# A change to a kernel

A Trainium2 kernel in raw Bass. Each change is traced through the code before it is run; then its result is given, and at the end why.

## The inputs

From the reference program:

~~~python
D_MODEL = 1024
BATCH = 1
SEQ = 256
DEPTH = 2
HEAD_DIM = 64
N_Q_HEADS = 8
N_KV_HEADS = 2
GQA_GROUP = N_Q_HEADS // N_KV_HEADS
ATTN_WIDTH = N_Q_HEADS * HEAD_DIM
KV_WIDTH = N_KV_HEADS * HEAD_DIM
N_CONV_GROUPS = 8
CONV_WIDTH = N_CONV_GROUPS * HEAD_DIM
MIX_WIDTH = ATTN_WIDTH + CONV_WIDTH
CONV_K = 3
WINDOW = 128
BLOCK = 128
D_FF = 2816
NORM_EPS = 1e-6
Q_END = ATTN_WIDTH
K_END = Q_END + KV_WIDTH
V_END = K_END + KV_WIDTH
CB_END = V_END + CONV_WIDTH
CC_END = CB_END + CONV_WIDTH
CH_END = CC_END + CONV_WIDTH
IN_WIDTH = CH_END
DEPTH_2 = 1
N_META = 16
GRID_W = 64
EPS = 1e-6
MLA_HEADS = 8
MLA_NOPE = 128
MLA_ROPE = 64
MLA_V = 128
MLA_Q_RANK = 256
MLA_KV_RANK = 256
MLA_WIDTH = MLA_HEADS * MLA_V
ROPE_BASE = 10000.0
Q_BLOCK = 128
NA_HEADS = 16
NA_HEAD_DIM = 64
NA_WIDTH = NA_HEADS * NA_HEAD_DIM
NA_WIN_R = 8
NA_WIN_C = 16
D_INNER = MLA_WIDTH + NA_WIDTH
IN_SIZES = (MLA_Q_RANK, MLA_KV_RANK, MLA_ROPE, MLA_WIDTH, NA_WIDTH, NA_WIDTH, NA_WIDTH, NA_WIDTH)
def setup_inputs(seed=0):
    out = dict(first_inputs(seed))
    for name, value in second_inputs(seed + 1).items():
        if name != "x":
            out[name + "_2"] = value
    return out
def setup_inputs(seed=0):
    import zlib
    import numpy as np
    out = dict(_drawn_inputs(seed))
    spreads = {}
    factors = {'attn_sink': 4.513,
     'norm_w_2': 6.012,
     'q_lat_norm_w_2': 8.0,
     'kv_lat_norm_w_2': 8.0,
     'mla_qn_w_2': 8.0,
     'mla_qpe_w_2': 8.0,
     'mla_kn_w_2': 8.0,
     'mla_kpe_w_2': 8.0,
     'na_q_norm_w_2': 8.0,
     'na_k_norm_w_2': 8.0,
     'na_meta_bias_2': 3.65}
    for name, (base, spread) in spreads.items():
        noise = np.random.default_rng([zlib.crc32(name.encode()), seed]).standard_normal(out[name].shape)
        drawn = base * np.exp(spread * noise) if base else spread * noise
        out[name] = jnp.asarray(drawn.astype(out[name].dtype))
    for name, factor in factors.items():
        out[name] = (out[name] * factor).astype(out[name].dtype)
    return out
~~~

## The kernel

This version passes the check below. Parts that the changes do not touch are left out, as marked.

~~~python
from contextlib import ExitStack
import numpy as np
import concourse.bass as bass
from concourse import mybir
F32 = mybir.dt.float32
F32R = mybir.dt.float32r
ACT = mybir.ActivationFunctionType
ALU = mybir.AluOpType
AX_X = mybir.AxisListType.X
P = 128
D = 1024
KT = D // P
T = 256
META = 16
TM = T + META
LAYERS = 2
FF = 2816
FT = FF // P
EPS = 1e-6
MASKED = -1e30
HEADS, HD, BLK = 8, 64, 128
QT = HEADS * HD // P
CT = 4
MH, MN, MR = 8, 128, 64
NH = 16
GW, WR, WC = 64, 4, 16
RELR, RELC = 15, 31
SLOTS = 4
PRIME = 1
LEAD = SLOTS - 1
# ... lines 31 to 39 left out
        self.pieces, self.start, self.before, self.w8, self.cols = pieces, start, before, w8, cols
# ... lines 41 to 45 left out
    phases, before, w8 = {}, [0] * SLOTS, 0
# ... lines 47 to 51 left out
        before = [b + u for b, u in zip(before, slot_uses(pieces, start))]
# ... lines 53 to 56 left out
MLA_PIECES = 2 + 1 + 2 + 2 + 2 + 2 + 1 + 8
NA_PIECES = 24
FILL = 8 + 8
FILL0 = MLA_PIECES + NA_PIECES
SECOND = FILL0 + FILL + 8
def mla_outputs():
    outs, piece = [], 0
# ... lines 64 to 73 left out
    outs = [("naq", j, base + j) for j in range(8)]
# ... lines 75 to 78 left out
LAG = 1
NORM_WIDTH = {"kv": 256, "kpe": 64, "ql": 256, "kn": 128, "qn": 128, "qpe": 64, "naq": 64, "nak": 64}
TOKENS = {"kv": TM, "kpe": TM, "ql": T, "kn": TM, "qn": T, "qpe": T, "naq": T, "nak": TM, "gate": T}
G_NORM = 0
G_CONV = G_NORM + 8 * KT
G_SINK = G_CONV + LAYERS * CT * 3
G_HEAD = G_SINK + LAYERS * HEADS
HEAD_GAIN = {"kv": 0, "ql": 2, "kn": 4, "qn": 5, "kpe": 6, "qpe": 7, "naq": 8, "nak": 9}
SMALL = G_HEAD + 10
def build(nc, xT, metaT, w8, wd, small, mats, btab, rope, colmask, metabias, relbias, out):
    with ExitStack() as ctx:
        def sem(name):
            return ctx.enter_context(nc.semaphore(name))
        def sb(name, shape, dt=F32, stack=ctx):
            return stack.enter_context(nc.sbuf_tensor(name, shape, dt))
        x = sb("x_res", [P, KT, TM])
# ... lines 95 to 102 stand in the diff
        g32 = sb("gated_32", [P, 2, T])
# ... lines 104 to 113 stand in the diff
        rop = sb("rope_sb", [P, 2, TM])
        cmask = sb("colmask_sb", [P, GW])
        metab = sb("metabias_sb", [P, NH, META])
        mx = sb("row_max", [P, 2 * NH])
        nm = sb("neg_max", [P, 2 * NH])
        sums = sb("row_sums", [P, 2 * NH])
# ... lines 120 to 125 stand in the diff
            glo = sb("g_lo", [P, FT, T], F32R, first)
            bt = sb("btab_sb", [P, HEADS, 3 * BLK], F32, first)
            q32 = sb("q_32", [P, QT, T], F32, first)
            k32 = sb("k_32", [P, T], F32, first)
            v32 = sb("v_32", [P, 2, P], F32, first)
            cc32 = sb("conv_c", [P, T], F32, first)
            u = sb("conv_u", [P, T + 2], F32, first)
            ya = sb("conv_ya", [P, T], F32, first)
# ... lines 134 to 139 stand in the diff
            kn = sb("k_heads", [P, 8, TM], F32, second)
            qn = sb("q_heads", [P, 8, T], F32, second)
            qp = sb("q_rope", [P, MH // 2, T], F32, second)
# ... lines 143 to 150 stand in the diff
        raw_full = [sem(f"raw_full{s}") for s in range(SLOTS)]
        hi_ready = [sem(f"hi_ready{s}") for s in range(SLOTS)]
        lo_ready = [sem(f"lo_ready{s}") for s in range(SLOTS)]
        w_used = [sem(f"w_used{s}") for s in range(SLOTS)]
# ... lines 155 to 161 stand in the diff
        ln_done, rstd_done = sem("ln_done"), sem("rstd_done")
        h32_done, h_hi, h_lo = sem("h32_done"), sem("h_hi_done"), sem("h_lo_done")
        x_ready = [sem(f"x_ready{p}") for p in range(2)]
        gate_scaled = [sem(f"gate_scaled{p}") for p in range(2)]
        up_scaled = [sem(f"up_scaled{p}") for p in range(2)]
        silu_done = [sem(f"silu_done{p}") for p in range(2)]
        g_mul = [sem(f"g_mul{p}") for p in range(2)]
        g_hi = [sem(f"g_hi_done{p}") for p in range(2)]
        g_lo = [sem(f"g_lo_done{p}") for p in range(2)]
        qkv_done = sem("qkv_done")
        rs2_done = sem("rs2_done")
        vt_done, v_done = sem("vt_done"), sem("v_done")
        cc_done, u_done, y_step = sem("cc_done"), sem("u_done"), sem("y_step")
        m_done, mix_hi, mix_lo = sem("m_done"), sem("mix_hi"), sem("mix_lo")
        sc_done, s_add, mx_done, nm_done = sem("sc_done"), sem("s_add"), sem("mx_done"), sem("nm_done")
# ... lines 177 to 186 stand in the diff
        fill_taken = sem("fill_taken")
        y_done, y_hi, y_lo = sem("y_done"), sem("y_hi_done"), sem("y_lo_done")
        res_done, stored = sem("res_done"), sem("stored")
# ... lines 190 to 192 left out
            return layer * LAYER_USES[ph.slot(i)] + lap + (ph.uses(i) + PRIME)
        def uses0(n):
# ... lines 195 to 208 stand in the diff
            for s in raw_full:
                sp.sem_inc(s, 16 * PRIME)
            for p in range(2):
                half = slice(p * KT // 2, (p + 1) * KT // 2)
                sp.dma_start(x[:, half, 0:T], xT[:, half]).then_inc(x_loaded[p], 16)
            def load(src, cols, slot, count):
                sp.wait_ge(lo_ready[slot], count - 1)
                sp.dma_start(raw[:, slot, 0:cols], src).then_inc(raw_full[slot], 16)
# ... lines 217 to 242 left out
        @block.gpsimd
        def _(pool):
# ... lines 245 to 252 stand in the diff
                    if k == 0:
                        pool.tensor_copy(acc[:, 0:n], sq[:, 0, 0:n]).then_inc(acc_step, 1)
# ... lines 255 to 267 left out
            for l in range(LAYERS):
                add_squares(3 * l + 1)
                for jj in range(CT):
# ... lines 271 to 275 left out
                    for n, at in enumerate((ya, yb, yc)):
                        pool.tensor_scalar(at[:], u[:, 2 - n:T + 2 - n], tap[2 - n], None, ALU.mult).then_inc(y_step, 1)
                    pool.wait_ge(y_step, c * 6 + (3 + PRIME))
                    pool.tensor_tensor(yb[:], yb[:], yc[:], ALU.add).then_inc(y_step, 1)
                    pool.wait_ge(y_step, c * 6 + (4 + PRIME))
                    pool.tensor_tensor(ya[:], ya[:], yb[:], ALU.add).then_inc(y_step, 1)
                    pool.wait_ge(y_step, c * 6 + (5 + PRIME))
                    pool.tensor_tensor(ya[:], ya[:], rs[:, 0, 0:T], ALU.mult).then_inc(y_step, 1)
                add_squares(3 * l + 2)
# ... lines 285 to 301 stand in the diff
                act.sem_inc(s, PRIME)
            act.dma_start(sml[:], small).then_inc(g_loaded, 16)
            def split(slot, cols, count):
                act.wait_ge(raw_full[slot], count * 16)
                act.wait_ge(w_used[slot], count - 1)
                act.activation(whi[:, slot, 0:cols], raw[:, slot, 0:cols], ACT.Copy).then_inc(hi_ready[slot], 1)
# ... lines 308 to 449 left out
            def split2(piece):
                if piece < SECOND:
                    split(piece % SLOTS, PT8, uses2(piece))
            def gate_tanh(j, b):
                if 2 <= j < 8:
                    act.wait_ge(silu_all, j - 1)
                elif j >= 10:
                    act.wait_ge(fill_taken, j - 9)
# ... lines 458 to 464 stand in the diff
                    for piece in pieces[0:1]:
                        split2(piece + LEAD)
# ... lines 467 to 473 left out
                    if g is not None and outs[st["groups"][g][0]][0] in latw:
                        for i in st["groups"][g]:
# ... lines 476 to 479 left out
                            act.activation(yhi[:, off + k * wid:off + (k + 1) * wid], h32[:, c, 0:wid],
                                           ACT.Copy).then_inc(h_hi, 1)
                    i = n - LAG
                    g = st["done_at"].get(i)
                    if g is not None:
                        members = st["groups"][g]
                        kind = outs[members[0]][0]
                        m = st["normed"][members[-1]]
                        act.wait_ge(sq_used[m % 2], 3 * (m % 2) + m // 2 + 1)
# ... lines 489 to 531 stand in the diff
        def _(dve):
            for s in (*lo_ready, *gate_scaled, *up_scaled, *g_mul, *x_ready, s_add, o_done, cc_done, u_done, m_done):
# ... lines 534 to 637 left out
            def denominators(n, a, b, add_sink):
                dve.wait_ge(exp_done, n + 1)
                src = sums
                if add_sink:
                    dve.tensor_tensor(den[:, a:b], sums[:, a:b], es[:, a:b], ALU.add).then_inc(den_done, 1)
                    dve.wait_ge(den_done, n + 1)
                    src = den
                dve.reciprocal(rec[:, a:b], src[:, a:b]).then_inc(rec_done, 1)
# ... lines 646 to 726 left out
            for k in range(KT):
                dve.scalar_tensor_tensor(out=x[:, k, 0:T], in0=x[:, k, 0:T], scalar=sml[:, 6 * KT + k:6 * KT + k + 1],
# ... lines 729 to 735 stand in the diff
            def normed_dst(kind, k, c):
                if kind in latw:
                    return h32[:, c, 0:TOKENS[kind]]
                if kind in ("kpe", "qpe"):
                    return S[:, c % 2, 0:TOKENS[kind]]
                return {"kn": kn, "nak": kn, "qn": qn, "naq": qn}[kind][:, k, :]
            def silu(count, j, gate, taken):
# ... lines 743 to 759 stand in the diff
                    pieces = st["pieces"].get(n, [])
                    for piece in pieces[0:1]:
                        split2(piece + LEAD)
                    i = n - LAG - 2
                    if i in st["ropes"]:
                        c, nt = st["ropes"][i], TOKENS[outs[i][0]]
                        dst = kp[:] if outs[i][0] == "kpe" else qp[:, outs[i][1], :]
# ... lines 767 to 785 left out
                    if g is not None:
                        dve.wait_ge(rstd_done, 8 + g + 1)
                        for i in st["groups"][g]:
# ... lines 789 to 792 left out
                            gain = G_HEAD + HEAD_GAIN[kind] + (k if kind in latw else 0)
# ... lines 794 to 797 left out
                            ins.then_inc(pj_taken, 1)
                    i = n - LAG
                    if 0 <= i < len(outs):
# ... lines 801 to 885 stand in the diff
            for s in w_used:
                pe.sem_inc(s, PRIME)
            def product(o, slot, t, xh, xl, first, last, n=P):
                h, lo = whi[:, slot, t * P:(t + 1) * P], wlo[:, slot, t * P:(t + 1) * P]
                pe.matmul(o, h, xh, start=first, stop=False)
                pe.matmul(o, h, xl, start=False, stop=False)
                return pe.matmul(o, lo, xh, start=False, stop=last)
# ... lines 893 to 1012 left out
            def wout(l, q):
# ... lines 1014 to 1022 left out
                a.then_inc(w_used[s0], 1)
                b.then_inc(w_used[s1], 1)
                for o in range(2, KT):
                    slot = PHASES["wout"].slot(o)
                    pe.wait_ge(lo_ready[slot], uses("wout", o, l))
                    pe.wait_ge(x_ready[o % 2], q * 4 + (o // 2 + PRIME - 4))
                    for k in range(KT):
# ... lines 1030 to 1036 stand in the diff
                qkv(l, l * 3 + 1)
                conv(l)
                wout(l, l * 3 + 2)
# ... lines 1040 to 1046 left out
            def begin(piece):
                pe.wait_ge(lo_ready[piece % SLOTS], uses2(piece))
            def run(outs, n):
# ... lines 1050 to 1067 left out
                elif kind in ("kn", "qn", "qpe"):
# ... lines 1069 to 1073 left out
                    for i in range(2):
                        c = src + i * wid
                        mm = product(o[:, 0:TOKENS[kind]], slot, 2 * (k % 4) + i, yhi[:, c:c + wid],
                                     ylo[:, c:c + wid], i == 0, i == 1)
                elif kind == "uv":
                    tt = k % 3
                    if tt == 0:
# ... lines 1081 to 1089 stand in the diff
                        mm = pe.matmul(o[:], yhi[:, c:c + P], wl, start=False, stop=i == 1)
                else:
                    tt = k % 3
# ... lines 1093 to 1099 stand in the diff
                            pe.matmul(b[:], hlo[:, c:c + P], wh, start=False, stop=False)
                            mm = pe.matmul(b[:], hhi[:, c:c + P], wl, start=False, stop=kp_ == 3 and i == 1)
                        return mm
                    if tt == 0:
                        for kp_ in range(3):
                            begin(piece - 3 + kp_)
                            for tile in range(3):
                                mm = values(kp_, tile)
# ... lines 1108 to 1111 left out
            def sums_of(outs, st, n):
                g = st["done_at"].get(n)
                if g is not None:
# ... lines 1115 to 1118 left out
                    for a, i in enumerate(st["groups"][g]):
                        m = st["normed"][i]
                        sum_squares(m % 2, 32 + m // 2 + 1, a == 0, i == st["groups"][g][-1], TOKENS[kind],
# ... lines 1122 to 1134 stand in the diff
                        c, nt = st["ropes"][i], TOKENS[outs[i][0]]
                        pe.wait_ge(pj_taken, st["n0"] + i + 1)
                        if c >= 1:
# ... lines 1138 to 1207 stand in the diff
                    mm = product(o, slot, k, yhi[:, y], ylo[:, y], k == 0, k == KT - 1)
                mm.then_inc(w_used[slot], 1)
# ... lines 1210 to 1230 stand in the diff
                    mm = product(bank[o][:, 0:T], slot, k, yhi[:, y], ylo[:, y], k == 0, k == KT - 1)
                    if k == KT - 1:
                        mm.then_inc(w_used[slot], 1)
            for o in range(2, 8):
                piece = FILL0 + FILL + o
# ... lines 1236 to 1242 stand in the diff
    return n + 1 == len(outs) or outs[n + 1][2] != outs[n][2]
def mid_outputs(outs, n):
    before = 0 if outs is MLA else sum(not ends_piece(MLA, i) for i in range(len(MLA)))
# ... lines 1246 to 1249 left out
    for n, (kind, k, piece) in enumerate(outs):
        st["pieces"][n] = list(range(seen, piece + 1))
        seen = piece + 1
        if kind in NORM_WIDTH:
# ... lines 1254 to 1263 left out
MLA, NA = mla_outputs(), na_outputs()
ST_MLA = structure(MLA, 0, 0, 0, 0)
ST_NA = structure(NA, len(MLA), len(ST_MLA["groups"]), len(ST_MLA["normed"]), MLA_PIECES)
MLA_SCALE = float(np.float32((MN + MR) ** -0.5))
# ... lines 1268 to 1307 left out
    qlat, kvlat, kpe, gmla, naq, nak, nav, gna = (w[:, cut[i]:cut[i + 1]] for i in range(8))
# ... lines 1309 to 1315 left out
    for n, (kind, _, _) in enumerate(MLA):
# ... lines 1317 to 1351 left out
    bias = a["na_rel_bias_2"][0].reshape(NH, -1)
    at = [((np.arange(6)[None, :, None] + 5 - half) * RELC + WC - 1 + c[None, None, :] - c[:, None, None])
          for half in range(2)]
    rel = bias[:, np.concatenate(at, 0)]
# ... lines 1356 to 1370 left out
~~~

## The check

Each version is built for the chip and then run in the instruction-level simulator with its race detector on. The run must end, and the outputs must be finite and agree with the reference within bounds. A version can fail by a data race, a semaphore race, a deadlock, NaN or inf, wrong values, a read of memory that it has not written, or a refusal by the build. The simulator fills memory that was never written with NaN and refuses most reads of bytes that still belong to an earlier tile.

## Change 1, to the kernel above

~~~diff
--- before.py
+++ after.py
@@ -95,8 +95,8 @@
         raw = sb("w_raw", [P, SLOTS, PTD])
         whi = sb("w_hi", [P, SLOTS, PTD], F32R)
         wlo = sb("w_lo", [P, SLOTS, PTD], F32R)
-        hhi = sb("h_hi", [P, KT * TM + P - META], F32R)
-        hlo = sb("h_lo", [P, KT * TM + P - META], F32R)
+        hhi = sb("h_hi", [P, KT * TM], F32R)
+        hlo = sb("h_lo", [P, KT * TM], F32R)
         sq = sb("squares", [P, 2, TM])
         h32 = sb("h_32", [P, 4, TM])
         sg = sb("silu_gate", [P, 2, T])
@@ -104,10 +104,11 @@
         lnv = sb("ln_mean", [P, 2, TM])
         acc = lnv[:, 1]
         rs = sb("rstd", [P, 2, TM])
-        S = sb("scores_sb", [P, 2, 3 * BLK])
-        Pr = sb("probs", [P, 2, 3 * BLK])
-        PT = sb("probs_T", [P, 2, 3 * BLK])
-        O32 = sb("attn_out", [P, 2, D])
+        s_all = sb("scores_sb", [P, 4 * TM])
+        pr_all = sb("probs", [P, 4 * TM])
+        PT = sb("probs_T", [P, 4, 3 * BLK])
+        S, Pr = (a[:, 0:6 * BLK].rearrange("p (s c) -> p s c", s=2) for a in (s_all, pr_all))
+        S4, Pr4 = (a[:].rearrange("p (s c) -> p s c", s=4) for a in (s_all, pr_all))
         sml = sb("small_sb", [P, SMALL])
         mat = sb("mats_sb", [P, 3, P])
         ones = sb("ones_sb", [P, P])
@@ -120,6 +121,7 @@
         es = sb("sink_terms", [P, 2 * HEADS])
         den = sb("denominators", [P, 2 * NH])
         rec = sb("reciprocals", [P, 2 * NH])
+        vmask = sb("meta_rows", [P, 1])
         ident, ones64, rot = mat[:, 0, :], mat[:, 1, :], mat[:, 2, :]
         with ExitStack() as first:
             ghi = sb("g_hi", [P, FT, T], F32R, first)
@@ -134,6 +136,7 @@
             yb = sb("conv_yb", [P, T], F32, first)
             yc = sb("conv_yc", [P, T], F32, first)
             m32 = sb("mix_32", [P, 2, T], F32, first)
+            O32 = sb("attn_out", [P, 2, D // 2], F32, first)
         with ExitStack() as second:
             yhi = sb("y_hi", [P, 16 * T], F32R, second)
             ylo = sb("y_lo", [P, 16 * T], F32R, second)
@@ -143,8 +146,9 @@
             V = sb("v_heads", [P, 3, D], F32, second)
             kp = sb("k_rope", [P, TM], F32, second)
             sgate = sb("silu_all", [P, 8, T], F32, second)
-            rel = sb("rel_bias", [P, 2, 6, GW], F32, second)
-        QL0 = 2 * TM + P - META
+            rel = sb("rel_bias", [P, 4, TM], F32, second)
+        QL0 = 2 * TM
+        KEYS = (0, BLK, TM - BLK)
         latw = {"kv": (0, TM), "ql": (QL0, T)}
         bank = [ctx.enter_context(nc.psum_tensor(f"bank{i}", [P, 512], F32)) for i in range(8)]
         SCORE, TRANS, OUT, SUM = 4, (5, 7), (6, 1), 7
@@ -155,7 +159,7 @@
         x_loaded = [sem(f"x_loaded{p}") for p in range(2)]
         g_loaded = sem("g_loaded")
         c_loaded, b_loaded = sem("c_loaded"), sem("b_loaded")
-        const_set, pad_set = sem("const_set"), sem("pad_set")
+        const_set, second_set = sem("const_set"), sem("second_set")
         sq_done = [sem(f"sq_done{p}") for p in range(2)]
         acc_step, sum_done = sem("acc_step"), sem("sum_done")
         sq_used = [sem(f"sq_used{p}") for p in range(2)]
@@ -177,10 +181,11 @@
         exp_done, den_done, rec_done = sem("exp_done"), sem("den_done"), sem("rec_done")
         tr_done, pt_done, pv_done, o_done = sem("tr_done"), sem("pt_done"), sem("pv_done"), sem("o_done")
         ot_done = sem("ot_done")
+        pn_done = sem("pn_done")
         fx_done = sem("fx_done")
         pj_done, pj_taken = sem("pj_done"), sem("pj_taken")
         rot_done, rt_done, rope_done = sem("rot_done"), sem("rt_done"), sem("rope_done")
-        rel_loaded = [sem(f"rel_loaded{p}") for p in range(2)]
+        rel_loaded = [sem(f"rel_loaded{p}") for p in range(4)]
         rel_ready = sem("rel_ready")
         silu_all = sem("silu_all_done")
         th_done = sem("th_done")
@@ -195,14 +200,18 @@
             return n + PRIME
         def uses2(i):
             return LAYERS * LAYER_USES[i % SLOTS] + i // SLOTS + (1 + PRIME)
-        def y32(y):
-            return (sg if y >= 8 and y // 2 % 2 else g32)[:, y % 2]
+        def unit(v0, step, hh):
+            return v0 + 2 * step + hh
+        U0 = LAYERS * HEADS
+        STEPS0 = LAYERS * HEADS
         def wait_output(eng, outs, n):
             piece = outs[n][2]
             if ends_piece(outs, n):
                 eng.wait_ge(w_used[piece % SLOTS], uses2(piece))
             else:
                 eng.wait_ge(pj_done, mid_outputs(outs, n))
+        def fill_out(m):
+            return bank[7][:, m % 2 * T:(m % 2 + 1) * T]
         C_LOADS = 16 * 5
         @block.sync
         def _(sp):
@@ -245,8 +254,6 @@
             pool.sem_inc(y_step, PRIME)
             pool.memset(ones[:], 1.0).then_inc(const_set, 1)
             pool.memset(u[:, 0:2], 0.0).then_inc(const_set, 1)
-            pool.memset(hhi[:, KT * TM:].bitcast(F32), 0.0).then_inc(pad_set, 1)
-            pool.memset(hlo[:, KT * TM:].bitcast(F32), 0.0).then_inc(pad_set, 1)
             def add_squares(q, n=T, tiles=range(KT - 1)):
                 for i, k in enumerate(tiles):
                     pool.wait_ge(sq_done[k % 2], q * 4 + k // 2 + 1)
@@ -285,17 +292,17 @@
                 add_squares(3 * l + 3)
             add_squares(7, TM, range(0, KT, 2))
             pool.wait_ge(fx_done, KT)
-            pool.memset(yhi[:, 2 * TM:QL0].bitcast(F32), 0.0).then_inc(pad_set, 1)
-            pool.memset(ylo[:, 2 * TM:QL0].bitcast(F32), 0.0).then_inc(pad_set, 1)
-            for h in range(NH):
-                if h >= 2:
-                    pool.wait_ge(s_add, LAYERS * HEADS + 2 * (2 * (h - 1)) + PRIME)
-                pool.dma_start(rel[:, h % 2], relbias[h]).then_inc(rel_loaded[h % 2], 16)
-                pool.wait_ge(rel_loaded[h % 2], 16 * (h // 2 + 1))
-                if h == 0:
-                    pool.wait_ge(c_loaded, C_LOADS)
-                pool.tensor_tensor(rel[:, h % 2], rel[:, h % 2],
-                                   cmask[:].unsqueeze(1).broadcast_to([P, 6, GW]), ALU.add).then_inc(rel_ready, 1)
+            pool.wait_ge(c_loaded, C_LOADS)
+            for i in range(2 * NH):
+                h, t = 2 * (i // 4) + i % 2, i // 2 % 2
+                if i >= 4:
+                    pool.wait_ge(s_add, U0 + i - 3 + PRIME)
+                pool.dma_start(rel[:, i % 4, 0:T], relbias[h][:, 2 - 2 * t:6 - 2 * t, :].rearrange("p r c -> p (r c)"))\
+                    .then_inc(rel_loaded[i % 4], 16)
+                pool.tensor_copy(rel[:, i % 4, T:TM], metab[:, h, :])
+                pool.wait_ge(rel_loaded[i % 4], 16 * (i // 4 + 1))
+                r4 = rel[:, i % 4, 0:T].rearrange("p (r c) -> p r c", r=4)
+                pool.tensor_tensor(r4, r4, cmask[:].unsqueeze(1).broadcast_to([P, 4, GW]), ALU.add).then_inc(rel_ready, 1)
         @block.scalar
         def _(act):
             for s in (*hi_ready, *silu_done, pt_done):
@@ -458,7 +465,7 @@
                 act.activation(sg[:, j % 2], b, ACT.Tanh, scale=0.5).then_inc(th_done, 1)
             def y_high(y):
                 act.wait_ge(y_done, y + 1)
-                act.activation(yhi[:, y * T:(y + 1) * T], y32(y), ACT.Copy).then_inc(y_hi, 1)
+                act.activation(yhi[:, y * T:(y + 1) * T], g32[:, y % 2], ACT.Copy).then_inc(y_hi, 1)
             def projections(outs, st):
                 for n in range(len(outs) + 4):
                     pieces = st["pieces"].get(n, [])
@@ -489,43 +496,43 @@
                         if g - st["g0"] >= 2:
                             act.wait_ge(pj_taken, st["n0"] + st["groups"][g - 2][-1] + 1)
                         rstd(bank[6 + g % 2][:, 0:TOKENS[kind]], g % 2, NORM_WIDTH[kind], TOKENS[kind], 8 + g + 1)
-                    if outs is NA and 0 <= n - 2 < 8:
-                        y_high(n - 2)
                     for piece in pieces[1:]:
                         split2(piece + LEAD)
-            def probs_T(v):
-                act.wait_ge(tr_done, LAYERS * HEADS + v + 1)
-                b = 2 + v % 2
-                act.activation(PT[:, v % 2, 0:2 * BLK], bank[b][:, 0:2 * BLK], ACT.Copy)
-                act.activation(PT[0:META, v % 2, 2 * BLK:3 * BLK], bank[b][0:META, 2 * BLK:3 * BLK],
-                               ACT.Copy).then_inc(pt_done, 1)
-            def attention(v0, units, scale, from_psum):
-                for i in range(units + 2):
-                    m = i // 2
-                    if i >= 2:
-                        probs_T(v0 + i - 2)
-                    if i < units:
-                        v = v0 + i
-                        act.wait_ge(nm_done, LAYERS * HEADS + v + 1)
-                        src = bank[v % 2][:, 0:TM] if from_psum else S[:, v % 2, 0:TM]
-                        act.activation(Pr[:, v % 2, 0:TM], src, ACT.Exp, bias=nm[:, v % 32:v % 32 + 1], scale=scale,
-                                       accum_out=sums[:, v % 32:v % 32 + 1]).then_inc(exp_done, 1)
-                    if from_psum and i % 2 and m < 8:
-                        gate_tanh(m, sgate[:, m])
-                    if not from_psum and i % 2 == 0 and m < FILL:
-                        split2(FILL0 + m + LEAD)
-                    if not from_psum and i % 2 and m < 8:
-                        act.wait_ge(w_used[(FILL0 + m) % SLOTS], uses2(FILL0 + m))
-                        gate_tanh(8 + m, bank[6 + m % 2][:, 0:T])
+            def probs_T(v0, step):
+                for hh in range(2):
+                    v = unit(v0, step, hh)
+                    act.wait_ge(tr_done, U0 + v + 1)
+                    act.activation(PT[:, v % 4], bank[4 + hh][:, 0:3 * BLK], ACT.Copy).then_inc(pt_done, 1)
+            def attention(v0, steps, mla):
+                for i in range(steps + 3):
+                    if i < steps:
+                        for hh in range(2):
+                            v = unit(v0, i, hh)
+                            act.wait_ge(nm_done, U0 + v + 1)
+                            src = bank[2 * (i % 2) + hh][:, 0:TM] if mla else S4[:, v % 4]
+                            act.activation(Pr4[:, v % 4], src, ACT.Exp, bias=nm[:, v % 32:v % 32 + 1],
+                                           scale=1.0 if mla else -1.0, accum_out=sums[:, v % 32:v % 32 + 1])\
+                               .then_inc(exp_done, 1)
+                    if mla and i < steps:
+                        gate_tanh(i, sgate[:, i])
+                    if 1 <= i <= steps:
+                        probs_T(v0, i - 1)
+                    if not mla and i < FILL:
+                        split2(FILL0 + i + LEAD)
+                    if not mla and i < 8:
+                        act.wait_ge(w_used[(FILL0 + i) % SLOTS], uses2(FILL0 + i))
+                        gate_tanh(8 + i, fill_out(i))
+                    p = (i - 3) // 2
+                    if i >= 3 and i % 2:
+                        for y in (2 * p, 2 * p + 1) if mla else (8 + p,):
+                            y_high(y)
             projections(MLA, ST_MLA)
             act.preload_act_table_set("exp_and_others")
-            attention(0, 2 * MH, MLA_SCALE, True)
+            attention(0, MH, True)
             act.preload_act_table_set("natural_log_exp_and_others")
             projections(NA, ST_NA)
             act.preload_act_table_set("exp_and_others")
-            attention(2 * MH, 2 * NH, 1.0, False)
-            for i in range(8):
-                y_high(8 + i)
+            attention(2 * MH, NH, False)
             for piece in range(FILL0 + FILL, SECOND):
                 split2(piece + LEAD)
         @block.vector
@@ -729,7 +736,12 @@
                                          in1=rs[:, 0, 0:T], op0=ALU.mult, op1=ALU.mult).then_inc(fx_done, 1)
             dve.wait_ge(fx_done, KT)
             dve.wait_ge(c_loaded, C_LOADS)
+            for kind, factor in (("qn", MLA_SCALE), ("qpe", MLA_SCALE), ("naq", HD ** -0.5)):
+                gain = G_HEAD + HEAD_GAIN[kind]
+                dve.tensor_scalar(sml[:, gain:gain + 1], sml[:, gain:gain + 1], factor, None, ALU.mult)
+            dve.reduce_sum(vmask[:], ident[:, P - META:P], AX_X).then_inc(second_set, 1)
             norm(7, TM)
+            dve.wait_ge(second_set, 1)
             def split2(piece):
                 if piece < SECOND:
                     split(piece % SLOTS, PT8, uses2(piece))
@@ -743,17 +755,14 @@
                 dve.wait_ge(th_done, count + 1)
                 dve.scalar_tensor_tensor(out=sgate[:, j], in0=sg[:, count % 2], scalar=1.0, in1=gate,
                                          op0=ALU.add, op1=ALU.mult).then_inc(taken, 1)
-            def y_product(y, b):
-                dve.wait_ge(ot_done, LAYERS * QT + y + 1)
-                if 2 <= y < 10:
-                    dve.wait_ge(y_lo, min(y - 1, 8))
-                elif y >= 10:
-                    dve.wait_ge(y_lo, max(y - 3, 8))
-                dve.scalar_tensor_tensor(out=y32(y), in0=b[:, 0:T], scalar=0.5, in1=sgate[:, y % 8],
+            def y_product(y, o):
+                if y >= 2:
+                    dve.wait_ge(y_lo, y - 1)
+                dve.scalar_tensor_tensor(out=g32[:, y % 2], in0=o, scalar=0.5, in1=sgate[:, y % 8],
                                          op0=ALU.mult, op1=ALU.mult).then_inc(y_done, 1)
             def y_low(y):
                 dve.wait_ge(y_hi, y + 1)
-                dve.tensor_tensor(ylo[:, y * T:(y + 1) * T], y32(y),
+                dve.tensor_tensor(ylo[:, y * T:(y + 1) * T], g32[:, y % 2],
                                   yhi[:, y * T:(y + 1) * T].bitcast(F32), ALU.subtract).then_inc(y_lo, 1)
             def projections(outs, st):
                 for n in range(len(outs) + LAG + 3):
@@ -801,85 +810,78 @@
                         kind, k, _ = outs[i]
                         if kind in ("uv", "nav"):
                             c, tt = divmod(k, 3)
-                            np_ = P if tt < 2 else META
                             wait_output(dve, outs, i)
-                            dve.tensor_copy(V[0:np_, tt, c * 512:(c + 1) * 512], bank[out_bank(outs, i)][0:np_, :])\
-                               .then_inc(pj_taken, 1)
+                            v_out, v_in = V[:, tt, c * 512:(c + 1) * 512], bank[out_bank(outs, i)][:]
+                            if tt < 2:
+                                dve.tensor_copy(v_out, v_in).then_inc(pj_taken, 1)
+                            else:
+                                dve.tensor_scalar(v_out, v_in, vmask[:], None, ALU.mult).then_inc(pj_taken, 1)
                         if kind == "gate":
                             wait_output(dve, outs, i)
                             dve.tensor_copy(sgate[:, k], bank[i % 4][:, 0:T]).then_inc(pj_taken, 1)
-                    if outs is NA and 0 <= n - 3 < 8:
-                        y_low(n - 3)
-                    if outs is NA and 0 <= n - 1 < 8:
-                        y_product(n - 1, bank[4 + (n - 1) % 2])
                     for piece in pieces[1:]:
                         split2(piece + LEAD)
-            def out_second(v, width, dst):
-                dve.wait_ge(pv_done, LAYERS * HEADS + v + 1)
-                dve.wait_ge(rec_done, LAYERS * HEADS + v + 1)
-                dve.tensor_scalar(dst, bank[4 + v % 2][:, 0:width], rec[:, v % 32:v % 32 + 1], None, ALU.mult)\
-                   .then_inc(o_done, 1)
-            def attention(v0, units, width, mla):
-                for i in range(units + 3):
-                    m = i // 2
-                    if i < units:
-                        v = v0 + i
-                        h, t = i // 2, i % 2
-                        c = v % 32
-                        dve.wait_ge(sc_done, LAYERS * HEADS + v + 1)
+            def neg_max(v0, step, mla):
+                for hh in range(2):
+                    v = unit(v0, step, hh)
+                    c, scores = v % 32, bank[2 * (step % 2) + hh][:, 0:TM]
+                    dve.wait_ge(sc_done, U0 + v + 1)
+                    if mla:
+                        dve.tensor_reduce(nm[:, c:c + 1], scores, AX_X, ALU.max, negate=True).then_inc(nm_done, 1)
+                    else:
+                        i = v - v0
+                        dve.wait_ge(rel_ready, i + 1)
+                        dve.tensor_tensor_reduce(S4[:, v % 4], scores, rel[:, i % 4], -1.0, 3.0e38, ALU.add, ALU.min,
+                                                 nm[:, c:c + 1]).then_inc(s_add, 1)
+            def normalise(v0, step):
+                v = unit(v0, step, 0)
+                c = v % 32
+                dve.wait_ge(exp_done, U0 + v + 2)
+                dve.reciprocal(rec[:, c:c + 2], sums[:, c:c + 2]).then_inc(rec_done, 1)
+                dve.wait_ge(rec_done, STEPS0 + v // 2 + 1)
+                for hh in range(2):
+                    pr = Pr4[:, (v + hh) % 4]
+                    dve.tensor_scalar(pr, pr, rec[:, c + hh:c + hh + 1], None, ALU.mult).then_inc(pn_done, 1)
+            def attention(v0, steps, mla):
+                for i in range(steps + 4):
+                    if 1 <= i <= steps:
+                        normalise(v0, i - 1)
+                    if i < steps:
+                        neg_max(v0, i, mla)
+                    if mla and i < steps:
+                        silu(i, i, sgate[:, i], silu_all)
+                    if not mla and i < FILL:
+                        split2(FILL0 + i + LEAD)
+                    m = i - 1
+                    if not mla and 0 <= m < 8:
+                        silu(8 + m, m, fill_out(m), fill_taken)
+                    elif not mla and 8 <= m < FILL:
+                        piece, o = FILL0 + m, m - 8
+                        dve.wait_ge(w_used[piece % SLOTS], uses2(piece))
+                        dve.tensor_tensor(x[:, o, 0:T], fill_out(m), x[:, o, 0:T], ALU.add).then_inc(fill_taken, 1)
+                    if i >= 4 and i % 2 == 0:
+                        p = (i - 4) // 2
+                        for y in (2 * p, 2 * p + 1) if mla else (8 + p,):
+                            y_low(y)
+                    if i >= 3 and i % 2:
+                        p = (i - 3) // 2
                         if mla:
-                            dve.reduce_max(mx[:, c:c + 1], bank[v % 2][:, 0:TM], AX_X).then_inc(mx_done, 1)
+                            for hh in range(2):
+                                dve.wait_ge(pv_done, U0 + unit(v0, i - 2, hh) + 1)
+                                y_product(2 * p + hh, bank[6 + p % 2][:, hh * T:(hh + 1) * T])
                         else:
-                            if t == 0:
-                                dve.wait_ge(rel_ready, h + 1)
-                            if i >= 2:
-                                dve.wait_ge(exp_done, LAYERS * HEADS + v - 1)
-                            dve.scalar_tensor_tensor(
-                                out=S[:, v % 2, 0:T], in0=bank[v % 2][:, 0:T], scalar=HD ** -0.5,
-                                in1=rel[:, h % 2, 2 - 2 * t:6 - 2 * t, :].rearrange("p r c -> p (r c)"),
-                                op0=ALU.mult, op1=ALU.add).then_inc(s_add, 1)
-                            dve.scalar_tensor_tensor(
-                                out=S[:, v % 2, T:TM], in0=bank[v % 2][:, T:TM], scalar=HD ** -0.5,
-                                in1=metab[:, h, :], op0=ALU.mult, op1=ALU.add).then_inc(s_add, 1)
-                            dve.wait_ge(s_add, LAYERS * HEADS + 2 * (i + 1) + PRIME)
-                            dve.reduce_max(mx[:, c:c + 1], S[:, v % 2, 0:TM], AX_X).then_inc(mx_done, 1)
-                        dve.wait_ge(mx_done, LAYERS * HEADS + v + 1)
-                        dve.tensor_scalar(nm[:, c:c + 1], mx[:, c:c + 1], -(MLA_SCALE if mla else 1.0), None,
-                                          ALU.mult).then_inc(nm_done, 1)
-                    if i >= 1 and i <= units:
-                        v = v0 + i - 1
-                        denominators(LAYERS * HEADS + v, v % 32, v % 32 + 1, False)
-                    if i >= 3:
-                        h, t = (i - 3) // 2, (i - 3) % 2
-                        out_second(v0 + i - 3, width, O32[:, t, h * width:(h + 1) * width])
-                    if mla and i % 2 and m < 8:
-                        silu(m, m, sgate[:, m], silu_all)
-                    if not mla and i % 2 and m < FILL:
-                        split2(FILL0 + m + LEAD)
-                    m = i // 2 - 1
-                    if not mla and i % 2 == 0 and 0 <= m < FILL:
-                        if m < 8:
-                            silu(8 + m, m, bank[6 + m % 2][:, 0:T], fill_taken)
-                        else:
-                            piece, o = FILL0 + m, m - 8
-                            dve.wait_ge(w_used[piece % SLOTS], uses2(piece))
-                            dve.tensor_tensor(x[:, o, 0:T], bank[6 + m % 2][:, 0:T], x[:, o, 0:T], ALU.add)\
-                               .then_inc(fill_taken, 1)
+                            dve.wait_ge(pv_done, U0 + unit(v0, i - 2, 1) + 1)
+                            y_product(8 + p, bank[6][:, p % 2 * T:(p % 2 + 1) * T])
             projections(MLA, ST_MLA)
-            attention(0, 2 * MH, P, True)
+            attention(0, MH, True)
             projections(NA, ST_NA)
-            attention(2 * MH, 2 * NH, HD, False)
-            for i in range(10):
-                if i < 8:
-                    y_product(8 + i, bank[2 + i % 4])
-                if i >= 2:
-                    y_low(8 + i - 2)
+            attention(2 * MH, NH, False)
             for o in range(8):
                 piece = FILL0 + FILL + o
                 split2(piece + LEAD)
                 dve.wait_ge(w_used[piece % SLOTS], uses2(piece))
                 dve.wait_ge(fill_taken, FILL)
-                dve.tensor_tensor(x[:, o, 0:T], bank[(0, 1, 6, 7)[o % 4]][:, 0:T], x[:, o, 0:T], ALU.add)\
+                dve.tensor_tensor(x[:, o, 0:T], bank[o % 4][:, 0:T], x[:, o, 0:T], ALU.add)\
                    .then_inc(res_done, 1)
         @block.tensor
         def _(pe):
@@ -1030,7 +1032,6 @@
                         mm = product(bank[2 + o % 2][:, 0:T], slot, k, ghi[:, k, :], glo[:, k, :], k == 0, k == KT - 1)
                     mm.then_inc(w_used[slot], 1)
             pe.wait_ge(const_set, 2)
-            pe.wait_ge(pad_set, 2)
             with pe.Fori(0, LAYERS) as l:
                 gate_up("gu1", l, 0, l * 3)
                 down("dn1", l, 0, l * 3 + 1)
@@ -1081,9 +1082,8 @@
                         begin(piece)
                     if k == 0:
                         pe.wait_ge(h_lo, 8 * KT + 2)
-                        pe.wait_ge(pad_set, 4)
                     for i in range(2):
-                        c = latw["kv"][0] + i * TM + tt * P
+                        c = latw["kv"][0] + i * TM + KEYS[tt]
                         wh, wl = whi[:, slot, i * 512:(i + 1) * 512], wlo[:, slot, i * 512:(i + 1) * 512]
                         pe.matmul(o[:], yhi[:, c:c + P], wh, start=i == 0, stop=False)
                         pe.matmul(o[:], ylo[:, c:c + P], wh, start=False, stop=False)
@@ -1093,7 +1093,7 @@
                     def values(kp_, tile):
                         s = (piece - 3 + kp_) % SLOTS
                         for i in range(2):
-                            c = (2 * kp_ + i) * TM + tile * P
+                            c = (2 * kp_ + i) * TM + KEYS[tile]
                             b = bank[out_bank(outs, n - tt + tile)]
                             wh, wl = whi[:, s, i * 512:(i + 1) * 512], wlo[:, s, i * 512:(i + 1) * 512]
                             pe.matmul(b[:], hhi[:, c:c + P], wh, start=kp_ + i == 0, stop=False)
@@ -1122,13 +1122,12 @@
                                     6 + g % 2, lhs)
             def projections(outs, st):
                 for n in range(len(outs) + LAG + 2):
-                    nav = n < len(outs) and outs[n][0] == "nav"
                     if n < len(outs):
-                        if nav and outs[n][1] == 0:
-                            pe.wait_ge(y_done, 8)
                         if n >= 4:
                             pe.wait_ge(pj_taken, st["n0"] + n - 3)
                         run(outs, n)
+                    if outs is NA and n == LAG:
+                        pe.wait_ge(y_done, 8)
                     sums_of(outs, st, n - LAG)
                     i = n - LAG - 1
                     if i in st["ropes"]:
@@ -1138,70 +1137,77 @@
                             pe.wait_ge(rt_done, c)
                         pe.matmul(bank[SCORE][:, 0:nt], rot, S[:, c % 2, 0:nt], start=True, stop=True)\
                           .then_inc(rot_done, 1)
-                    if outs is NA and n < 8:
-                        if n == 0:
-                            pe.wait_ge(o_done, LAYERS * HEADS + 2 * MH + PRIME)
-                        if n >= 2:
-                            pe.wait_ge(y_done, n - 1)
-                        feature_major(bank[4 + n % 2], n)
-            def feature_major(b, j):
-                for t in range(2):
-                    tr = pe.transpose(b[:, t * P:(t + 1) * P], O32[:, t, j * P:(j + 1) * P], ident)
-                tr.then_inc(ot_done, 1)
-            def transposes(v):
-                pe.wait_ge(exp_done, LAYERS * HEADS + v + 1)
-                pe.wait_ge(pt_done, LAYERS * HEADS + v - 1 + PRIME)
-                o, pr = bank[2 + v % 2], Pr[:, v % 2]
-                pe.transpose(o[:, 0:BLK], pr[:, 0:BLK], ident)
-                pe.transpose(o[:, BLK:2 * BLK], pr[:, BLK:2 * BLK], ident)
-                pe.transpose(o[0:META, 2 * BLK:3 * BLK], pr[:, 2 * BLK:TM], ident).then_inc(tr_done, 1)
-            def values_of(v, h, width):
-                pe.wait_ge(pt_done, LAYERS * HEADS + v + (1 + PRIME))
-                pe.wait_ge(o_done, LAYERS * HEADS + v - 1 + PRIME)
-                o, pt = bank[4 + v % 2][:, 0:width], PT[:, v % 2]
-                c = slice(h * width, (h + 1) * width)
-                pe.matmul(o, pt[:, 0:BLK], V[:, 0, c], start=True, stop=False)
-                pe.matmul(o, pt[:, BLK:2 * BLK], V[:, 1, c], start=False, stop=False)
-                pe.matmul(o, pt[0:META, 2 * BLK:3 * BLK], V[0:META, 2, c], start=False, stop=True)\
-                  .then_inc(pv_done, 1)
-            def fill(m, half):
+            def scores(v0, step, mla):
+                p, tok = step // 2, slice(step % 2 * P, (step % 2 + 1) * P)
+                for hh in range(2):
+                    v, o = unit(v0, step, hh), bank[2 * (step % 2) + hh][:, 0:TM]
+                    if mla:
+                        if step >= 2:
+                            pe.wait_ge(exp_done, U0 + v - 3)
+                        pe.matmul(o, qn[:, 2 * p + hh, tok], kn[:, 2 * p + hh, :], start=True, stop=False)
+                    else:
+                        if step >= 2:
+                            pe.wait_ge(s_add, U0 + v - v0 - 3 + PRIME)
+                        r = slice(hh * HD, (hh + 1) * HD)
+                        pe.matmul(o, qn[r, p, tok], kn[r, p, :], start=True, stop=True).then_inc(sc_done, 1)
+                for hh in range(2) if mla else ():
+                    r, o = slice(hh * MR, (hh + 1) * MR), bank[2 * (step % 2) + hh][:, 0:TM]
+                    pe.matmul(o, qp[r, p, tok], kp[r, :], start=False, stop=True).then_inc(sc_done, 1)
+            def transposes(v0, step):
+                for hh in range(2):
+                    v = unit(v0, step, hh)
+                    pe.wait_ge(pn_done, v + 1)
+                    if step >= 1:
+                        pe.wait_ge(pt_done, U0 + v - 1 + PRIME)
+                    for n, c in enumerate(KEYS):
+                        tr = pe.transpose(bank[4 + hh][:, n * BLK:(n + 1) * BLK], Pr4[:, v % 4, c:c + BLK], ident)
+                    tr.then_inc(tr_done, 1)
+            def values_of(v0, step, mla):
+                p, t = step // 2, step % 2
+                if t == 0 and p >= 2:
+                    pe.wait_ge(y_done, 2 * p - 2 if mla else 8 + p - 1)
+                def value(n, hh):
+                    v, h = unit(v0, step, hh), 2 * p + hh
+                    if mla:
+                        at = hh * T + t * P
+                        o, w = bank[6 + p % 2][:, at:at + P], V[:, n, h * P:(h + 1) * P]
+                    else:
+                        at = p % 2 * T + t * P
+                        o, w = bank[6][hh * HD:(hh + 1) * HD, at:at + P], V[:, n, h * HD:(h + 1) * HD]
+                    mm = pe.matmul(o, w, PT[:, v % 4, n * BLK:(n + 1) * BLK], start=n == 0, stop=n == 2)
+                    if n == 2:
+                        mm.then_inc(pv_done, 1)
+                if mla:
+                    for hh in range(2):
+                        pe.wait_ge(pt_done, U0 + unit(v0, step, hh) + (1 + PRIME))
+                        for n in range(3):
+                            value(n, hh)
+                else:
+                    pe.wait_ge(pt_done, U0 + unit(v0, step, 1) + (1 + PRIME))
+                    for n in range(3):
+                        for hh in range(2):
+                            value(n, hh)
+            def fill(m):
                 piece = FILL0 + m
-                if half == 0:
-                    begin(piece)
-                    if m >= 2:
-                        pe.wait_ge(fill_taken, m - 1)
-                    if m == 8:
-                        pe.wait_ge(y_lo, 8)
-                for k in range(4 * half, 4 * half + 4):
+                begin(piece)
+                if m >= 2:
+                    pe.wait_ge(fill_taken, m - 1)
+                if m == 8:
+                    pe.wait_ge(y_lo, 8)
+                for k in range(KT):
                     xh, xl = hcols(k) if m < 8 else (yhi[:, k * T:(k + 1) * T], ylo[:, k * T:(k + 1) * T])
-                    mm = product(bank[6 + m % 2][:, 0:T], piece % SLOTS, k, xh, xl, k == 0, k == KT - 1)
-                if half:
-                    mm.then_inc(w_used[piece % SLOTS], 1)
-            def attention(v0, units, width, mla):
-                for i in range(units + 3):
-                    if i < units:
-                        v, h, t = v0 + i, i // 2, i % 2
-                        if i >= 2:
-                            if mla:
-                                pe.wait_ge(exp_done, LAYERS * HEADS + v - 1)
-                            else:
-                                pe.wait_ge(s_add, LAYERS * HEADS + 2 * (i - 1) + PRIME)
-                        o, tok = bank[v % 2][:, 0:TM], slice(t * P, (t + 1) * P)
-                        if mla:
-                            r = h % 2 * MR
-                            pe.matmul(o, qn[:, h, tok], kn[:, h, :], start=True, stop=False)
-                            pe.matmul(o, qp[r:r + MR, h // 2, tok], kp[r:r + MR, :], start=False, stop=True)\
-                              .then_inc(sc_done, 1)
-                        else:
-                            r = h % 2 * HD
-                            pe.matmul(o, qn[r:r + HD, h // 2, tok], kn[r:r + HD, h // 2, :], start=True, stop=True)\
-                              .then_inc(sc_done, 1)
-                    if not mla and i // 2 < FILL:
-                        fill(i // 2, i % 2)
-                    if 3 <= i:
-                        values_of(v0 + i - 3, (i - 3) // 2, width)
-                    if 1 <= i <= units:
-                        transposes(v0 + i - 1)
+                    mm = product(fill_out(m), piece % SLOTS, k, xh, xl, k == 0, k == KT - 1)
+                mm.then_inc(w_used[piece % SLOTS], 1)
+            def attention(v0, steps, mla):
+                for i in range(steps + 2):
+                    if i < steps:
+                        scores(v0, i, mla)
+                        if not mla:
+                            fill(i)
+                    if i >= 2:
+                        values_of(v0, i - 2, mla)
+                    if 1 <= i <= steps:
+                        transposes(v0, i - 1)
             def y_tiles(o, slot, y0):
                 for k in range(KT):
                     y = slice((y0 + k) * T, (y0 + k + 1) * T)
@@ -1210,21 +1216,14 @@
             projections(MLA, ST_MLA)
             pe.wait_ge(rope_done, 1 + MH // 2)
             pe.wait_ge(pj_taken, len(MLA))
-            attention(0, 2 * MH, P, True)
+            attention(0, MH, True)
             projections(NA, ST_NA)
             pe.wait_ge(pj_taken, len(MLA) + len(NA))
-            pe.wait_ge(y_done, 8)
-            attention(2 * MH, 2 * NH, HD, False)
-            pe.wait_ge(o_done, LAYERS * HEADS + 2 * MH + 2 * NH + PRIME)
-            for j in range(4):
-                feature_major(bank[2 + j], j)
+            attention(2 * MH, NH, False)
             for piece in (FILL0 + FILL, FILL0 + FILL + 1):
                 begin(piece)
             pe.wait_ge(fill_taken, FILL)
             for k in range(KT):
-                if k < 4:
-                    pe.wait_ge(y_done, 8 + k + 1)
-                    feature_major(bank[2 + k], 4 + k)
                 pe.wait_ge(y_lo, 8 + k + 1)
                 for o in range(2):
                     slot, y = (FILL0 + FILL + o) % SLOTS, slice((8 + k) * T, (9 + k) * T)
@@ -1236,7 +1235,7 @@
                 begin(piece)
                 if o >= 4:
                     pe.wait_ge(res_done, o - 3)
-                y_tiles(bank[(0, 1, 6, 7)[o % 4]][:, 0:T], piece % SLOTS, 8)
+                y_tiles(bank[o % 4][:, 0:T], piece % SLOTS, 8)
 def out_bank(outs, n):
     return (4, 5, 0, 1, 2, 3)[outs[n][1]] if outs[n][0] == "nav" else n % 4
 def ends_piece(outs, n):
~~~

### Trace

1. Inventory, in diff order.
 - `hhi`/`hlo` lose 112 pad columns.
 - `S`/`Pr` become views of `s_all`/`pr_all` with four-slot views `S4`/`Pr4`. `PT` gets four slots. `vmask` is new. `O32` moves to `first`, at half width.
 - `rel` becomes `[P, 4, TM]`. `QL0` is 2*TM and `KEYS = (0, 128, 144)`.
 - Semaphores: `pad_set` goes, `second_set` and `pn_done` arrive, `rel_loaded` has 4.
 - Helpers: `unit`, `fill_out` (halves of bank 7), and `y32` goes.
 - Pool: pad memsets go and the rel loop runs 32 units.
 - ACT: `y_high` reads `g32`, `probs_T` reads banks 4/5, and `attention` runs by steps of two units.
 - DVE: gains are prescaled, `vmask` is built, V tile 2 is masked, and `neg_max`, `normalise` and a new `attention` arrive.
 - PE: overlapping key tiles, new scores, transposes, values and fill. `feature_major` goes. The last tiles use banks 0 to 3.

2. Padding and `KEYS`. Are columns past the tokens still read? Tile 2 reads `c = i * TM + 144` to +127, ending at column 271 of each 272-wide block. For `yhi`, block 1 ends at 543 and `QL0 = 544`. No pad is read, so the removed `pad_set` waits guard nothing.

3. Overlap of tiles 1 and 2. Tokens 144 to 255 appear in both. `vmask` sums `ident[:, 112:128]`, giving 1 on partitions 112 to 127 and 0 elsewhere. V tile 2 is multiplied by it, so only tokens 256 to 271 count there. `Pr4[:, v % 4, 144:272]` matches those rows. `vmask` has an explicit `second_set` increment and wait before use. No value error follows.

4. Gains. `qn`, `qpe` and `naq` gain columns are scaled once, by MLA_SCALE twice and 0.125. The writes precede the `reduce_sum` that increments `second_set`, and DVE is a strict FIFO. The DVE readers come after the wait. The MLA maximum then uses `negate=True` and ACT uses scale 1.0. Consistent.

5. MLA counts. U0 = 16. Unit v runs 0 to 15. In step 0, PE writes banks 0 and 1 and increments `sc_done` to 17 and 18. DVE waits 17 and 18, and each reduce increments `nm_done`, to 17 then 18. ACT waits 17 and 18. In step 4, v = 8 and 9, with waits 25 and 26. In step 7, v = 14 and 15, and `nm_done` ends at 32. The base of 16 agrees with the old wait `LAYERS * HEADS + v + 1` on the same semaphore.

6. MLA normalisation. `normalise(0)` waits `exp_done` 18, increments `rec_done` to 17 and waits 16 + 0 + 1 = 17. `pn_done` starts at 0 and reaches 2, and PE waits `v + 1`, that is 1 and 2. `transposes` waits `pt_done` 16 + v - 1 + PRIME from step 1. The old copy of v - 2 is therefore done before banks 4/5 are rewritten. These close.

7. MLA output. Step i = 3 on DVE handles p = 0, units 2 and 3. `y_product(0, ...)` waits only `pv_done` for unit 2, then reads the first half of bank 6. PE may then be writing `value(n, 1)` in the second half of that bank. The bytes are disjoint. The Trainium skill's PSUM page says different-engine accesses to one bank and quadrant collide whatever the columns. Does a line order them? None does. This is a possible bank conflict. Whether it is reported depends on overlap and on how the detector treats disjoint columns.

8. y buffers. y = 2 waits `y_lo` 1, and `y_low(0)` and `y_low(1)` run at DVE step 4, before the products of step 5. ACT `y_high` for p = 0 sits at step 3. PE for p = 2 waits `y_done` 2, met by the products of step 3. No cycle in the MLA phase.

9. Rel loop. Pool i = 0 gives h 0, t 0. i = 1 gives h 1, t 0. i = 2 gives h 0, t 1. i = 31 gives h = 2*7 + 1 = 15, t 1. This matches `unit` order. Slot reuse at i = 4 waits `s_add` 16 + 1 + PRIME, which is unit 0 of NA consumed. The copy of `metab` and the DMA cover 256 + 16 columns. `c_loaded` is waited first.

10. NA scores arithmetic. `tensor_tensor_reduce` writes -(score + rel) into `S4` and its minimum into `nm`. ACT then computes exp(-S4 + nm), which is the right exponential.

11. NA counts. v0 = 16. At step 0, v = 16 and 17, and PE increments `sc_done` to 33 and 34. DVE takes the `else` branch, whose instruction ends `nm[:, c:c + 1]).then_inc(s_add, 1)`. `then_inc(nm_done, 1)` stands only in the `if mla` branch.
 ACT, in both phases, runs `act.wait_ge(nm_done, U0 + v + 1)`, which for v = 16 is 33. Step 5 left `nm_done` at 32.

12. Does another line raise `nm_done` after MLA? The removed loop had a `tensor_scalar` ending `.then_inc(nm_done, 1)` for both kinds. Its replacement for NA has none. The printed `normalise`, `silu`, `y_product` and `attention` lines increment other semaphores, and ACT has no alternative branch waiting on `s_add`. The count stays at 32.

13. Following the stall. ACT stops before its first NA `Exp`, so `exp_done` stays at 16 + 16 = 32. DVE at step 1 calls `normalise(16, 0)`, which waits `exp_done` 16 + 16 + 2 = 34, and stops. PE at step 1 reaches `transposes(16, 0)`, which waits `pn_done` 17 while the count is 16, and stops. No engine can raise `nm_done`. Every schedule arrives here.

14. Remaining places. `fill_out` puts fills m and m + 1 in the two halves of bank 7. PE fill(1) requires no `fill_taken`, so it could write while ACT reads fill 0: another possible bank overlap. NA value groups for hh 0 and 1 occupy partitions 0 to 63 and 64 to 127, so different quadrants, and their start flags do not clear each other's bits. The last tiles in banks 0 to 3 follow the scores.

15. Weighing. The possible bank overlaps in steps 7 and 14 touch disjoint columns and depend on timing, though the one in step 7 lies earlier in the run. The missing `nm_done` increment is certain on every schedule. The forecast is that the kernel stops at the first neighbourhood-attention unit, with ACT waiting for 33 on a semaphore held at 32.

Verdict before the run: it deadlocks (chance of passing: 3 in 100).

### Result

The version failed with a data race.

~~~text
PsumBankConflict: PSUM bank conflict (core 0): DVE READ(bank6) and the earlier PE WRITE(bank6) both use PSUM bank 6, partitions 0-31, and nothing orders them: the earlier instruction is PE instruction #8289 and engine DVE is only synchronized with PE instructions through #8286.
Prior Instruction I-7114 :  PE Matmult out=[dt.float32@bank6_set+384:[[512, 128], [1, 128]]] in=[dt.float32@probs_T_set+1408:[[1536, 128], [1, 128]], dt.float32@v_heads_set+2176:[[3072, 128], [1, 128]]] start_tensor_calc=False stop_tensor_calc=True tile_size=(128, 128) tile_position=(0, 0)  update:S[pv_done]++1
Current Instruction I-4069 : DVE TensorScalarPtr wait:S[pv_done]>=19 out=[dt.float32@gated_32_set:[[512, 128], [1, 256]]] in=[dt.float32@bank6_set:[[512, 128], [1, 256]], 0.5, dt.float32@silu_all_set:[[2048, 128], [1, 256]]] op0=AluOpType.mult reverse0=False op1=AluOpType.mult reverse1=False apply_transpose=False is_tensor_scalar_addr=False is_scalar_tensor_tensor=True is_tensor_tensor_scan=False negate_second_output=False  update:S[y_done]++1
~~~

## Trying a fix

Step 7 found this: `pv_done` at 19 covers unit 2, ending at PE #8286. PE #8289 ends unit 3, at bank 6 offset 384. `y_product` must await unit 3. Steps 12 and 14 expose further gaps; NA bank 6 and the range `steps + 4` need correction too.

~~~diff
--- before.py
+++ after.py
@@ -509,5 +509,8 @@
                         for hh in range(2):
                             v = unit(v0, i, hh)
-                            act.wait_ge(nm_done, U0 + v + 1)
+                            if mla:
+                                act.wait_ge(nm_done, U0 + v + 1)
+                            else:
+                                act.wait_ge(s_add, U0 + v - v0 + 1 + PRIME)
                             src = bank[2 * (i % 2) + hh][:, 0:TM] if mla else S4[:, v % 4]
                             act.activation(Pr4[:, v % 4], src, ACT.Exp, bias=nm[:, v % 32:v % 32 + 1],
@@ -844,5 +847,5 @@
                     dve.tensor_scalar(pr, pr, rec[:, c + hh:c + hh + 1], None, ALU.mult).then_inc(pn_done, 1)
             def attention(v0, steps, mla):
-                for i in range(steps + 4):
+                for i in range(steps + 3):
                     if 1 <= i <= steps:
                         normalise(v0, i - 1)
@@ -868,5 +871,5 @@
                         if mla:
                             for hh in range(2):
-                                dve.wait_ge(pv_done, U0 + unit(v0, i - 2, hh) + 1)
+                                dve.wait_ge(pv_done, U0 + unit(v0, i - 2, 1) + 1)
                                 y_product(2 * p + hh, bank[6 + p % 2][:, hh * T:(hh + 1) * T])
                         else:
@@ -1165,6 +1168,6 @@
             def values_of(v0, step, mla):
                 p, t = step // 2, step % 2
-                if t == 0 and p >= 2:
-                    pe.wait_ge(y_done, 2 * p - 2 if mla else 8 + p - 1)
+                if t == 0 and p >= (2 if mla else 1):
+                    pe.wait_ge(y_done, 2 * p - 2 if mla else 8 + p)
                 def value(n, hh):
                     v, h = unit(v0, step, hh), 2 * p + hh
@@ -1191,6 +1194,6 @@
                 piece = FILL0 + m
                 begin(piece)
-                if m >= 2:
-                    pe.wait_ge(fill_taken, m - 1)
+                if m >= 1:
+                    pe.wait_ge(fill_taken, m)
                 if m == 8:
                     pe.wait_ge(y_lo, 8)
@@ -1203,10 +1206,10 @@
                     if i < steps:
                         scores(v0, i, mla)
-                        if not mla:
-                            fill(i)
                     if i >= 2:
                         values_of(v0, i - 2, mla)
                     if 1 <= i <= steps:
                         transposes(v0, i - 1)
+                    if not mla and i < steps:
+                        fill(i)
             def y_tiles(o, slot, y0):
                 for k in range(KT):
~~~

Both MLA products await unit 3. NA values and fills await the preceding readers of banks 6 and 7. `fill(i)` moves after `transposes` because its stricter wait would otherwise block `probs_T`, `split2` and `fill_taken` in a cycle. NA `Exp` awaits `s_add` from 18. Range `steps + 3` removes MLA step 11, which would await `pv_done` 35 while it stops at 32. Untested reduce semantics and hidden lines remain risks. Chance of passing: 77 in 100.

The patched version passed the check.

The run confirms the edits of all six hunks together; the patched version was not run on a chip. It cures the reported fault: both products await unit 3. The other edits were not tested alone. What is given up is PE writing the next fill, the next NA pair, or an MLA pair's second unit, beside a read of the previous one. The forecast's cycle through `split2` is likely rather than shown, since DVE's `split` body is left out. No further place shows in the printed lines.

## Why change 1 failed

The rule that decides the case goes by PSUM bank and 32-partition quadrant, not by columns; the Trainium skill's PSUM page gives it. Before the change each unit's output had bank `4 + v % 2` to itself until `o_done`, and products waited for `ot_done`. A chip would be harmed too when the accesses overlap: that page reports error 1004 and mostly wrong data for colliding readers. This kernel's chip timing is not run.

The trace in hindsight. Step 7 found the pair and the missing order, but left open "how the detector treats disjoint columns", and step 15 ranked it below the stall as merely possible. The page it cited already disregards columns, and the order is missing on every schedule. MLA attention also precedes the first NA unit, so this fault comes first.

The trace missed an earlier stall, which was not run. DVE's `for i in range(steps + 4)` reaches `i = 11` in MLA, where `p = 4` and `step` is 9, and waits `pv_done` 16 + 18 + 1 = 35. The count ends at 32, and PE cannot reach NA attention, because its NA projections wait `pj_taken` from the stopped DVE. The NA stall of steps 11 to 13 therefore lay behind this one, and step 13's "Every schedule arrives here" and the stopping place that step 15 forecasts are false. Its missing `nm_done` increment is genuine by the code, and the patched version has ACT wait `s_add` there.

Taken alone, that NA stall most likely catches DVE a step earlier than step 13 says: at step 0, after `neg_max`, DVE calls `split2(FILL0 + i + LEAD)`, and ACT makes the high part of that piece only after the `Exp` at which it is stopped. The body of DVE's `split` is not printed.

Step 14's fill overlap in bank 7 was genuine by the code too (not run alone). The patched version makes each fill wait for the previous one to be taken.

Step 14 missed a twin: NA `y_product(8 + p, bank[6][:, p % 2 * T:(p % 2 + 1) * T])` reads one half while PE may write pair `p + 1` in the other, because `y_done` is awaited only from `p >= 2`, and there `8 + p - 1` covers only the product of pair `p - 2`. The patched version waits `8 + p` from `p = 1`.

To carry over. When a change packs outputs of several units into one PSUM bank, check that each read by another engine is ordered against every matmul that writes that bank and quadrant, whatever the columns: it waits for the earlier ones, and the later ones wait for it. Rank a missing order by where it stands in the program, as certain for the checker. Check a lengthened loop at its last index too.
